# A change to a kernel

A Trainium2 kernel in raw Bass. Each change is traced through the code before it is run; then its result is given, and at the end why.

## The inputs

From the reference program:

~~~python
D_MODEL = 1024
BATCH = 1
SEQ = 256
DEPTH = 2
GRID_W = 64
CTX_LEN = 256
N_MIXERS = 3
MOD_CHUNKS = 6
NORM_EPS = 1e-6
SGU_CHUNK = 128
SGU_WIDTH = 2 * D_MODEL
SGU_GROUPS = 8
SGU_GROUP_DIM = SGU_WIDTH // SGU_GROUPS
POOL_WINDOWS = (2, 4, 8, 16)
POOL_WIDTH = D_MODEL
POOL_GROUPS = len(POOL_WINDOWS)
POOL_GROUP_DIM = POOL_WIDTH // POOL_GROUPS
HEAD_DIM = 128
N_Q_HEADS = D_MODEL // HEAD_DIM
N_KV_HEADS = 2
Q_PER_KV = N_Q_HEADS // N_KV_HEADS
AXIS_DIM = HEAD_DIM // 2
ROPE_THETA = 10000.0
ATTN_BLOCK = 128
PEER_HEADS = 8
PEER_KEYS = 128
PEER_EXPERTS = PEER_KEYS * PEER_KEYS
PEER_TOPK = 16
PEER_QDIM = 256
PEER_HALF = PEER_QDIM // 2
PEER_CHUNK = 128
kernel_name = 'hybrid_diffusion_sgu_pool_gqa_peer'
_drawn_inputs = setup_inputs
def setup_inputs(seed: int = 0) -> dict:
    key = jax.random.key(seed)
    ks = iter(jax.random.split(key, 32))
    def nrm(shape, scale):
        return jax.random.normal(next(ks), shape, jnp.float32) * scale
    d = D_MODEL
    n_sgu = len(range(0, DEPTH, N_MIXERS))
    n_pool = len(range(1, DEPTH, N_MIXERS))
    n_attn = len(range(2, DEPTH, N_MIXERS))
    qkv_w = (N_Q_HEADS + 2 * N_KV_HEADS) * HEAD_DIM
    return {
        'x': nrm((BATCH, SEQ, d), 1.0),
        'c': nrm((BATCH, d), 1.0),
        'ctx': nrm((BATCH, CTX_LEN, d), 1.0),
        'c_ctx': nrm((d,), 1.0),
        'ada_w': nrm((DEPTH, d, MOD_CHUNKS * d), 0.5 * d ** -0.5),
        'ada_b': nrm((DEPTH, MOD_CHUNKS * d), 0.02),
        'norm1_g': 1.0 + nrm((DEPTH, d), 0.05),
        'norm2_g': 1.0 + nrm((DEPTH, d), 0.05),
        'sgu_w_in': nrm((n_sgu, d, 2 * SGU_WIDTH), d ** -0.5),
        'sgu_v_gain': 1.0 + nrm((n_sgu, SGU_WIDTH), 0.05),
        'sgu_w_s': nrm((n_sgu, SGU_GROUPS, SGU_CHUNK, SGU_CHUNK), SGU_CHUNK ** -0.5),
        'sgu_b_s': 1.0 + nrm((n_sgu, SGU_GROUPS, SGU_CHUNK), 0.05),
        'sgu_w_out': nrm((n_sgu, SGU_WIDTH, d), SGU_WIDTH ** -0.5),
        'pool_w_in': nrm((n_pool, d, POOL_WIDTH), d ** -0.5),
        'pool_w_grp': nrm((n_pool, POOL_GROUPS, POOL_GROUP_DIM, POOL_GROUP_DIM), POOL_GROUP_DIM ** -0.5),
        'pool_scale': 1.0 + nrm((n_pool, POOL_WIDTH), 0.05),
        'pool_w_out': nrm((n_pool, POOL_WIDTH, d), POOL_WIDTH ** -0.5),
        'attn_w_qkv': nrm((n_attn, d, qkv_w), d ** -0.5),
        'attn_q_gain': 1.0 + nrm((n_attn, HEAD_DIM), 0.05),
        'attn_k_gain': 1.0 + nrm((n_attn, HEAD_DIM), 0.05),
        'attn_w_o': nrm((n_attn, N_Q_HEADS * HEAD_DIM, d), (N_Q_HEADS * HEAD_DIM) ** -0.5),
        'peer_w_q': nrm((DEPTH, d, PEER_HEADS * PEER_QDIM), d ** -0.5),
        'peer_k1': nrm((DEPTH, PEER_HEADS, PEER_KEYS, PEER_HALF), PEER_HALF ** -0.5),
        'peer_k2': nrm((DEPTH, PEER_HEADS, PEER_KEYS, PEER_HALF), PEER_HALF ** -0.5),
        'peer_u': nrm((DEPTH, PEER_EXPERTS, d), d ** -0.5),
        'peer_v': nrm((DEPTH, PEER_EXPERTS, d), PEER_HEADS ** -0.5),
        'final_gain': 1.0 + nrm((d,), 0.05),
    }
def setup_inputs(seed=0):
    import zlib
    import numpy as np
    out = dict(_drawn_inputs(seed))
    spreads = {}
    factors = {'norm2_g': 2.966, 'sgu_v_gain': 4.01, 'sgu_b_s': 4.168, 'pool_scale': 4.04}
    for name, (base, spread) in spreads.items():
        noise = np.random.default_rng([zlib.crc32(name.encode()), seed]).standard_normal(out[name].shape)
        drawn = base * np.exp(spread * noise) if base else spread * noise
        out[name] = __import__('jax').numpy.asarray(drawn.astype(out[name].dtype))
    for name, factor in factors.items():
        out[name] = (out[name] * factor).astype(out[name].dtype)
    return out
~~~

## The kernel

This version passes the check below. Parts that the changes do not touch are left out, as marked.

~~~python
from contextlib import ExitStack
import concourse.bass as bass
import numpy as np
from concourse import mybir
P = 128
D = 1024
KT = D // P
T = 256
TT = T // P
LAYERS = 2
CHUNKS = 6
EPS = 1e-6
# ... lines 13 to 37 left out
def build(nc, xt_d, c_d, ada_d, adab_d, n1_d, n2_d, fg_d, w_in_d, vg_d, ws_d, bs_d, w_out_d, p_in_d, p_grp_d,
          ps_d, p_out_d, w_q_d, k1_d, k2_d, u_d, v_d, out_d):
# ... lines 40 to 45 left out
    for layer in range(LAYERS):
# ... lines 47 to 50 left out
    with ctx:
        def sb(name, shape, dt=fp32, at=None):
            return (at or ctx).enter_context(nc.sbuf_tensor(name, shape, dt))
        def sem(name):
            return ctx.enter_context(nc.semaphore(name))
        XT = sb("XT", [P, KT, T])
# ... lines 57 to 82 left out
        mod = sb("mod", [P, LAYERS * CHUNKS * KT])
        adab = sb("adab", [P, LAYERS * CHUNKS * KT])
        n1 = sb("n1", [P, LAYERS * KT])
        n2 = sb("n2", [P, LAYERS * KT])
        fg = sb("fg", [P, KT])
# ... lines 88 to 102 left out
        with ExitStack() as mix:
            UV = sb("UV", [P, 32, T], at=mix)
# ... lines 105 to 108 left out
            hf = sb("hf", [P, KT, T], at=mix)
# ... lines 110 to 134 left out
            S = sb("S", [P, TT, 2 * HEADS, KEYS], at=tk)
# ... lines 136 to 152 left out
        O = [ctx.enter_context(nc.psum_tensor(f"O{b}", [P, 512], fp32)) for b in range(2)]
        O23 = ctx.enter_context(nc.psum_tensor("O23", [P, D], fp32))
        O += [O23[:, 0:HALF], O23[:, HALF:]]
# ... lines 156 to 166 left out
        s_hl = sem("s_hl")
        s_sum = sem("s_sum")
        s_query = sem("s_query")
        s_query_sum = sem("s_query_sum")
        s_acc = sem("s_acc")
        s_row = sem("s_row")
        s_cond = sem("s_cond")
        s_filled = sem("s_filled")
        s_shift = sem("s_shift")
        s_raw = [sem(f"s_raw{x}") for x in range(RAW)]
        s_h = sem("s_h")
        s_l0 = sem("s_l0")
        s_l1 = sem("s_l1")
        s_low = sem("s_low")
        s_low_p = sem("s_low_p")
        s_pe = sem("s_pe")
        s_bank_a = sem("s_bank_a")
        s_bank_v = sem("s_bank_v")
        s_res = sem("s_res")
        s_sq = sem("s_sq")
        s_ms = sem("s_ms")
        s_tot = sem("s_tot")
        s_std = sem("s_std")
        s_inv = sem("s_inv")
        s_rstd = sem("s_rstd")
        s_first_l = sem("s_first_l")
        s_unit = sem("s_unit")
        s_fraw = [sem(f"s_fraw{x}") for x in range(9)]
        s_gain = sem("s_gain")
# ... lines 196 to 201 stand in the diff
        s_ssq = sem("s_ssq")
        s_vstd = sem("s_vstd")
        s_vn = sem("s_vn")
        s_mixed = sem("s_mixed")
        s_sv = sem("s_sv")
        s_gf = sem("s_gf")
        s_gH = sem("s_gH")
        s_gL = sem("s_gL")
        s_sc = sem("s_sc")
        s_scc = sem("s_scc")
        s_diff = sem("s_diff")
        s_exp = sem("s_exp")
        s_sel = sem("s_sel")
        s_selT = sem("s_selT")
        s_eq = sem("s_eq")
        s_one = sem("s_one")
        s_grid = sem("s_grid")
        s_gated = sem("s_gated")
        s_gH2 = sem("s_gH2")
        s_gL2 = sem("s_gL2")
        s_oc_a = sem("s_oc_a")
        s_oc_v = sem("s_oc_v")
        s_ot = sem("s_ot")
        s_pooled = sem("s_pooled")
        s_pg = sem("s_pg")
        s_late = sem("s_late")
        s_vstep = sem("s_vstep")
        s_out = sem("s_out")
        block = ctx.enter_context(nc.Block())
        def pool_bank(n):
            return (O[0], O[1], O[2], O[3], ring[2], ring[3], O[0], O[1])[n]
        def gate_bank(g, tt):
            return (ring[0], ring[1], ring[2], ring[3], O[0], O[1], O[2], O[3])[2 * g + tt]
        def score_bank(b, tt):
            return O[2 * (b % 2) + tt]
        def wide_before(layer, t):
            return layer * WIDE_TILES + t - NARROW
        def modcol(layer, chunk, j=0, n=KT):
            at = (layer * CHUNKS + chunk) * KT + j
            return mod[:, at:at + n]
        wsn = sq[:, :, :].rearrange("p a b -> p (a b)").rearrange("p (c n) -> p c n", c=TT)
        MIX_AT = {3: (0, 1), 4: (2, 3), 5: (4, 5), 6: (6, 7), 8: (8, 9), 11: (10, 11), 13: (12, 13), 14: (14, 15)}
        HIGH_AT = {8: (0, 1), 9: (2, 3), 10: (4, 5), 11: (6, 7), 12: (8,), 13: (9, 10), 14: (11,), 15: (12, 13)}
        LOW_AT = {9: (0, 1), 10: (2, 3), 11: (4, 5), 12: (6, 7), 13: (8,), 14: (9, 10), 15: (11,)}
        bias_loads = [(adab[:, :], adab_d), (n1[:, :], n1_d)]
        small_loads = [(n2[:, :], n2_d), (fg[:, :], fg_d), (vg[:, :], vg_d), (ps[:, :], ps_d), (bs[:, :, :], bs_d),
# ... lines 248 to 253 stand in the diff
        U_ADA = (0, 1, 2, 4, 5, 6, 7, 8)
        OUT_LOADS = (6, 7, 9, 10, 11, 12)
        def gate_slot(m):
            return (m - ADA_FRONT + 2) % 6
        ADA_END = 12 * KT
        ADA_SLOTS = tuple(s for s in range(12) if s % 3 < 2)
        OUT_ADA = (1, 1, 1, 1, 1, 1, 0, 0, 1, 1, 0, 1, 1, 2, 0, 0)
        BLOCK_GROUPS = 3
        FRONT_RAW = range(3, 12)
        def raw_count(t):
            skipped = sum(x % RAW == t % RAW for x in FRONT_RAW)
            return 16 * (t // RAW + 1) - (16 * skipped if t >= FRONT_RAW.stop else 0)
        BLOCK_TILES = 4 * BLOCK_GROUPS
        V_LO, V_HI = BAND, 124
        W_V, W_U, W_OUT = BASE["w_v", 0], BASE["w_u", 0], BASE["w_out", 0]
        ACT_EVACS = 32
        QUERY_NARROW, QUERY_WIDE = 3, 13
        ACT_PER_LAYER = QUERY_NARROW + EXP_TILES
        SEARCH = BAND
        NARROW = 4
        WIDE_TILES = EXP_TILES - NARROW
        STEP_US = [1.71 + 1.32 * (n == 10) for n in range(23)]
        STEP_US += [2.38 + 1.5 * (n % 4 == 0) for n in range(16)] + [2.34, 2.34, 0.6, 2.9, 2.6] + [1.81, 2.5, 1.22] * 8 + [2.8]
        SUM_US, TILE_US, FIRST_SUM_US = 0.42, 2.84, 13.0
        SUMS_AFTER = {}
        clock, tile = 0.0, NARROW
        for n, us in enumerate(STEP_US):
            clock += us
# ... lines 282 to 290 left out
        def _(sp):
            def load(src, base, i, s, first=False):
                if not first:
                    sp.wait_ge(s_pe, 4 * i + (base + s - 3))
                tile = src[s] if first else src[ds(4 * i + s, 1)]
                sp.dma_start(raw[s % RAW][:, :], tile).then_inc(s_raw[s % RAW], 16)
            def load_early(m):
                if m >= ADA_FRONT + 4:
                    sp.wait_ge(s_acc, m - 6 + 1)
                sp.dma_start(ada_m[gate_slot(m)][:, :], ada_d[m]).then_inc(s_gates[gate_slot(m)], 16)
            def load_ada(place, m):
                sp.wait_ge(s_acc, m - len(place) + 1)
                sp.dma_start(place[m % len(place)][:, :], ada_d[m]).then_inc(s_ada[m % 4], 16)
            def load_front(n):
                sp.dma_start(ada_f[n][:, :], ada_d[n // 2 + (KT, 0)[n % 2]]).then_inc(s_front[n], 16)
            def load_gate(t):
                if t in FRONT_RAW:
                    if t == FRONT_RAW[-1]:
                        sp.wait_ge(s_acc, 1)
                    sp.dma_start(front_raw[t - 3][:, :], stream_dram["w_v", 0][t]).then_inc(s_fraw[t - 3], 16)
                else:
                    if t >= RAW:
                        sp.wait_ge(s_pe, t - RAW + 1)
                    sp.dma_start(raw[t % RAW][:, :], stream_dram["w_v", 0][t]).then_inc(s_raw[t % RAW], 16)
            def load_ada_v(x, k):
                sp.wait_ge(s_acc, KT * x + (ADA_V0 + k - 3))
                sp.dma_start(ada_v[k % 4][:, :], ada_d[ds(KT * x + (ADA_V0 + k), 1)]).then_inc(s_ada[k % 4], 16)
            sp.dma_start(csT[:, :], c_d).then_inc(s_first, 16)
            sp.dma_start(XT[:, :, :], xt_d).then_inc(s_x, 16)
# ... lines 320 to 330 left out
            for dst, src in small_loads:
                sp.dma_start(dst, src).then_inc(s_small, 16)
# ... lines 333 to 354 left out
            for name, layer, tiles in STREAM[3:]:
                src, base = stream_dram[name, layer], BASE[name, layer]
                done = 0
                if name == "w_q":
                    for s in range(4):
                        load(src, base, 0, s)
                    if layer == 0:
                        sp.wait_ge(s_acc, ADA_U0)
                        sp.dma_start(keys[:, 0], k1_d[0]).then_inc(s_keys, 16)
                        sp.dma_start(keys[:, 1], k2_d[0]).then_inc(s_keys, 16)
                        sp.wait_ge(s_mixed, SGU_FT)
                    else:
                        sp.wait_ge(s_pooled, PG)
                    sp.wait_ge(s_raw[0], raw_count(base))
                    sp.dma_start(spare[:, :], src[4]).then_inc(s_raw[0], 16)
                    for s in range(1, 4):
                        load(src, base, 1, s)
                    done = 8
                if name == "u":
                    with sp.Fori(0, BAND // 4) as i:
                        for s in range(4):
                            load(src, base, i, s)
                    for k in range(KT):
                        for s in range(4):
                            load(src, base, BAND // 4 + k, s)
                        if k == 0:
                            sp.wait_ge(s_sel, layer + 1)
                        load_ada(ada_u, ADA_U[layer] + k)
                    done = BAND + 4 * KT
                if (name, layer) == ("v", 0):
                    with sp.Fori(0, V_LO // 4) as i:
                        for s in range(4):
                            load(src, base, i, s)
                    with sp.Fori(0, (V_HI - V_LO) // 12) as x:
                        for s in range(12):
                            load(src, base, 3 * x + V_LO // 4, s)
                            if s in ADA_SLOTS:
                                load_ada_v(x, ADA_SLOTS.index(s))
                    done = V_HI
# ... lines 394 to 403 stand in the diff
            pool.memset(mean_w[:, :], 1.0 / D).then_inc(s_const, 1)
            pool.memset(eps[:, :], EPS).then_inc(s_const, 1)
            pool.iota(iota[:, :], [[1, KEYS]], base=0, channel_multiplier=0,
                      allow_small_or_imprecise_dtypes=True).then_inc(s_const, 1)
            pool.wait_ge(s_const, 4)
            pool.affine_select(out=ident[:, :], in_=ident[:, :], compare_op=ALU.not_equal, fill=1.0, base=0,
                               pattern=[[-1, P]], channel_multiplier=1).then_inc(s_const, 1)
            def low_second(base, i, s, n=1, place=None):
                pool.wait_ge(s_h, 4 * i + (base + s + 1))
                nc.gpsimd.tensor_tensor(wL[s % RAW][:, HALF:], (place or raw[s % RAW])[:, HALF:],
                                        wH[s % RAW][:, HALF:].bitcast(fp32), ALU.subtract).then_inc(s_l1, n)
            def low_early(s, n=1):
                pool.wait_ge(s_h, W_OUT + s + 1)
                for at in range(0, D, 2 * P):
                    ins = nc.gpsimd.tensor_tensor(wL[s][:, at:at + 2 * P], raw[s][:, at:at + 2 * P],
                                                  wH[s][:, at:at + 2 * P].bitcast(fp32), ALU.subtract)
                ins.then_inc(s_l1, n)
            def low_out(i, s, n=1):
                pool.wait_ge(s_h, 4 * i + (W_OUT + s + 1))
                nc.gpsimd.tensor_tensor(wL[s][:, :], raw[s][:, :], wH[s][:, :].bitcast(fp32), ALU.subtract).then_inc(s_l1, n)
            def front_low(t):
                pool.wait_ge(s_h, t + 1)
                for at in (0, HALF):
                    src = front_raw[t - 3] if t in FRONT_RAW else raw[t % RAW]
                    nc.gpsimd.tensor_tensor(wL[t % RAW][:, at:at + HALF], src[:, at:at + HALF],
                                            wH[t % RAW][:, at:at + HALF].bitcast(fp32), ALU.subtract).then_inc(s_first_l, 1)
            def low_whole(base, i, s):
                pool.wait_ge(s_h, 4 * i + (base + s + 1))
                nc.gpsimd.tensor_tensor(wL[s % RAW][:, :], raw[s % RAW][:, :], wH[s % RAW][:, :].bitcast(fp32),
                                        ALU.subtract).then_inc(s_low_p, 1)
            for layer in range(LAYERS):
                base, end = (0, BASE["p_in", 1])[layer], BASE["u", layer]
                if layer == 0:
                    for t in range(BLOCK_TILES):
                        front_low(t)
                    low_early(0, W_OUT + 1)
                    low_early(1)
                    low_early(2)
                    low_out(0, 3)
                    with pool.Fori(1, 4) as i:
                        for s in range(4):
                            low_out(i, s)
                else:
                    for s in (2, 3):
                        low_second(base, 0, s)
                    pool.wait_ge(s_l1, BASE["w_q", 1] - HALVES[1])
                for t in range(16):
                    low_second(BASE["w_q", layer], 0, t, place=spare if t == 4 else None)
                with pool.Fori(0, SEARCH // 4) as i:
                    for s in range(4):
                        low_whole(end, i, s)
                if layer == 0:
                    low_second(BASE["p_in", 1], 0, 0)
                    low_second(BASE["p_in", 1], 0, 1)
                    pool.wait_ge(s_h, BASE["p_in", 1] + 3)
                    pool.wait_ge(s_acc, ADA_U1)
                    pool.dma_start(UV[:, 0:8, :], p_grp_d).then_inc(s_late, 16)
# ... lines 461 to 466 stand in the diff
                act.wait_ge(s_raw[s % RAW], 16 * i + raw_count(base + s))
                nc.scalar.activation(wH[s % RAW][:, :], (place or raw[s % RAW])[:, :], ACT.Copy).then_inc(s_h, 1)
            def ahead(base, i, s):
                split_high(base, i, s + 3)
            def square(j):
                return nc.scalar.activation(sq[:, j, :], XT[:, j, :], ACT.Square).then_inc(s_sq, 1)
            def root(n):
                for tt in range(TT):
                    act.wait_ge(s_ms, TT * n + tt + 1)
                    nc.scalar.activation(std[:, tt:tt + 1], O[tt][:, 0:1], ACT.Sqrt, bias=eps[:, :]).then_inc(s_std, 1)
            def high_h(n, k):
                act.wait_ge(s_xn, KT * n + k + 1)
                nc.scalar.activation(hH[:, k, :], sq[:, k, :], ACT.Identity,
                                     bias=modcol(n // 2, 3 * (n % 2), k, 1)).then_inc(s_hH, 1)
            def norm(n):
                root(n)
                if n % 2:
                    split_high(BASE["w_q", n // 2], 0, 2)
                if n < NORMS - 1:
                    for k in range(KT):
                        high_h(n, k)
            def gated_high(f, count):
                act.wait_ge(s_gf, count)
                nc.scalar.activation(gH[:, f, :], UV[:, SGU_FT + f, :], ACT.Copy).then_inc(s_gH, 1)
            def warm():
                nc.scalar.activation(tick[:, 6:7], eps[:, :], ACT.Gelu)
            def warm_root():
                nc.scalar.activation(tick[:, 6:7], eps[:, :], ACT.Sqrt)
            for dst, src in bias_loads:
# ... lines 496 to 505 left out
            def front_h(k):
# ... lines 507 to 511 left out
                nc.scalar.activation(sq[:, k, :], sq[:, k, :], ACT.Copy, scale=gs[:, 0, k:k + 1]).then_inc(s_xn, 1)
# ... lines 513 to 517 left out
            def front_high(t):
                if t in FRONT_RAW:
# ... lines 520 to 522 left out
                    nc.scalar.activation(wH[t % RAW][:, :], front_raw[t - 3][:, :], ACT.Copy).then_inc(s_h, 1)
# ... lines 524 to 534 left out
            for x in range(2):
                nc.scalar.activation(cond[:, x * HALF:x * HALF + HALF], O[2 + x][:, :], ACT.Copy).then_inc(s_cond, 1)
            warm()
            for layer in range(LAYERS):
                if layer == 0:
# ... lines 540 to 544 left out
                    def tokens_squared(g):
                        for c in range(TT):
                            act.wait_ge(s_bank_a, 4 + 4 * g + 2 * c + 2)
                            nc.scalar.activation((sq, hf)[c][:, 2 * g:2 * g + 2, :].rearrange("p a b -> p (a b)"),
# ... lines 549 to 561 left out
                    for t in range(16):
# ... lines 563 to 569 left out
                        nc.scalar.activation(UV[:, t, :], ring[t % 4][:, 0:T], ACT.Gelu).then_inc(s_bank_a, 1)
# ... lines 571 to 577 left out
                    for x in range(2):
                        nc.scalar.activation(O[2 + x][:, :], cond[:, x * HALF:x * HALF + HALF], ACT.Copy).then_inc(s_filled, 1)
# ... lines 580 to 590 left out
                else:
                    base = BASE["p_in", 1]
                    def pooled_high(n):
                        act.wait_ge(s_pg, n + 1)
                        f = POOL_ORDER[n]
                        nc.scalar.activation(gH[:, n, :], pool_bank(n)[:, 0:T], ACT.Copy, scale=ps[:, f:f + 1])\
                            .then_inc(s_gH, 1)
                    def tile_out(j):
                        act.wait_ge(s_pe, base + j + 1)
                        nc.scalar.activation(Z[:, POOL_ORDER[j], PAD:PAD + T], ring[j % 4][:, 0:T], ACT.Copy)\
# ... lines 601 to 641 left out
                for t in range(16):
# ... lines 643 to 648 left out
                    if t < QUERY_NARROW:
                        nc.scalar.activation(UV[:, t, :], ring[t % 4][:, 0:T], ACT.Copy).then_inc(s_bank_a, 1)
                    else:
                        nc.scalar.activation(UV[:, t, :], ring[t % 4][:, T:2 * T], ACT.Copy).then_inc(s_query, 1)
                def experts(lo, hi):
                    with act.Fori(lo // 4, hi // 4) as i:
# ... lines 655 to 662 left out
                def search_experts(lo, hi, first=False):
                    with act.Fori(lo // 4, hi // 4) as i:
                        for s in range(4):
# ... lines 666 to 672 left out
                            nc.scalar.activation(R[:, ds(4 * i + s, 1), :], ring[s][:, T:2 * T], ACT.Copy)\
# ... lines 674 to 678 left out
                for t in range(40, 44):
# ... lines 680 to 684 left out
                    nc.scalar.activation(R[:, t, :], ring[t % 4][:, T:2 * T], ACT.Copy).then_inc(s_hl, 1)
# ... lines 686 to 694 left out
                def wide_experts(lo, hi):
                    with act.Fori(lo // 4, hi // 4) as i:
                        for s in range(4):
# ... lines 698 to 701 left out
                            nc.scalar.activation(R[:, ds(4 * i + (BAND + s), 1), :], ring[s][:, T:2 * T], ACT.Copy)\
# ... lines 703 to 709 left out
                def split_gated(i, s, first=False):
                    if not first:
                        act.wait_ge(s_pe, 4 * i + (BASE["v", layer] + s - 3))
                    nc.scalar.activation(gateH[s % 4][:, :], R[:, ds(4 * i + s, 1), :].rearrange("p a t -> p (a t)"),
                                         ACT.Copy).then_inc(s_gH2, 1)
                last = BAND // 4 - 1
                for s in range(4):
# ... lines 717 to 724 left out
                    nc.scalar.activation(R[:, BAND + 4 * last + s, :], ring[s][:, T:2 * T], ACT.Copy).then_inc(s_hl, 1)
# ... lines 726 to 729 left out
                    split_gated(i, s + 3)
                    split_high(base, i, s + 3)
                split_gated(0, 2, first=True)
                last = BAND // 4 - 1
                with act.Fori(0, last) as i:
                    for s in range(4):
                        ahead_gated(i, s)
                ahead_gated(last, 0)
                for s in (1, 2, 3):
                    split_high(base, last, s + 3)
                    if s == 1:
                        act.wait_ge(s_gated, NGRP * (2 * layer + 2))
                    split_gated(last, s + 3)
                with act.Fori(last + 1, 31) as i:
                    for s in range(4):
                        ahead_gated(i, s)
                warm_root()
                ahead_gated(31, 0)
                if layer < LAYERS - 1:
                    for s in (1, 2):
                        ahead(base, 31, s)
                act.wait_ge(s_half, layer + 1)
                for tt in range(TT):
                    nc.scalar.activation(otok[:, tt, 0:512], O[2 * tt][:, :], ACT.Copy).then_inc(s_oc_a, 1)
                act.wait_ge(s_pe, base + EXP_TILES)
                nc.scalar.activation(otok[:, 1, 512:1024], O[3][:, :], ACT.Copy).then_inc(s_oc_a, 1)
                for j in range(KT):
                    act.wait_ge(s_res, KT * layer + j + 1)
                    square(j)
# ... lines 759 to 764 stand in the diff
            def step(ins):
                steps[0] += 1
                ins.then_inc(s_vstep, 1)
                return steps[0]
            def after(n):
                dve.wait_ge(s_vstep, n)
            def low_first(base, i, s, n=1, place=None):
                width = D if base < W_OUT and base + 4 * i + s < W_OUT else HALF
                dve.wait_ge(s_h, 4 * i + (base + s + 1))
                nc.vector.tensor_tensor(wL[s % RAW][:, 0:width], (place or raw[s % RAW])[:, 0:width],
                                        wH[s % RAW][:, 0:width].bitcast(fp32), ALU.subtract).then_inc(s_l0, n)
            def front_low(t):
                dve.wait_ge(s_h, t + 1)
                nc.vector.tensor_tensor(wL[t % RAW][:, :], raw[t % RAW][:, :], wH[t % RAW][:, :].bitcast(fp32),
                                        ALU.subtract).then_inc(s_l0, 4)
            def low_tile(base, i, s):
                dve.wait_ge(s_h, 4 * i + (base + s + 1))
                nc.vector.tensor_tensor(wL[s % RAW][:, :], raw[s % RAW][:, :], wH[s % RAW][:, :].bitcast(fp32),
                                        ALU.subtract).then_inc(s_low, 1)
            def ahead(base, i, s):
                low_first(base, i, s + 2)
            def ahead_whole(base, i, s):
                low_tile(base, i, s + 2)
            def add_ada(tile, at):
                nc.vector.scalar_tensor_tensor(tile[:, :], tile[:, :], 1.0, cond[:, :], ALU.mult, ALU.mult,
                                               accum_out=mod[:, at:at + 1]).then_inc(s_acc, 1)
            def add_ada_psum(tile, at):
                both = O23[:, :]
                nc.vector.scalar_tensor_tensor(tile[:, :], tile[:, :], 1.0, both, ALU.mult, ALU.mult,
# ... lines 794 to 797 left out
            def ada_tile(place, m):
                dve.wait_ge(s_ada[m % 4], 16 * ((m - ADA_U0) // 4 + 1))
                add_ada(place[m % len(place)], m)
            def ada_early(m, psum=False):
                dve.wait_ge(s_gates[gate_slot(m)], 16 * ((m - ADA_FRONT + 2) // 6 + (gate_slot(m) > 1)))
                (add_ada_psum if psum else add_ada)(ada_m[gate_slot(m)], m)
            def modulations(lo_chunk, hi_chunk, norms, unit=None):
                lo, hi = lo_chunk * KT, hi_chunk * KT
                dve.wait_ge(s_acc, hi)
                last = step(nc.vector.tensor_tensor(mod[:, lo:hi], mod[:, lo:hi], adab[:, lo:hi], ALU.add))
                after(last)
                if unit is not None:
                    last = step(nc.vector.tensor_scalar(mod[:, lo:hi], mod[:, lo:hi], unit, None, ALU.mult))
                for m in norms:
                    gain = (n1, n2)[m % 2]
                    last = step(nc.vector.scalar_tensor_tensor(gs[:, m, :], modcol(m // 2, 3 * (m % 2) + 1), 1.0,
                                                               gain[:, m // 2 * KT:m // 2 * KT + KT], ALU.add, ALU.mult))
                after(last)
            def inverse_root(n):
                dve.wait_ge(s_std, TT * (n + 1))
                nc.vector.reciprocal(inv[:, :], std[:, :]).then_inc(s_inv, 1)
            def scaled(n, k):
                nc.vector.scalar_tensor_tensor(sq[:, k, :], XT[:, k, :], gs[:, n, k:k + 1], O[2][:, 0:T], ALU.mult,
                                               ALU.mult).then_inc(s_xn, 1)
            def low_h(n, k):
                dve.wait_ge(s_hH, KT * n + k + 1)
                nc.vector.scalar_tensor_tensor(hL[:, k, :], sq[:, k, :], modcol(n // 2, 3 * (n % 2), k, 1),
                                               hH[:, k, :].bitcast(fp32), ALU.add, ALU.subtract).then_inc(s_hin, 1)
            def norm(n):
# ... lines 827 to 836 stand in the diff
                scaled(n, 1)
                for k in range(KT):
                    low_h(n, k)
                    if k + 2 < KT:
                        scaled(n, k + 2)
                    if k == 3 and n % 2:
                        low_first(BASE["w_q", n // 2], 0, 2)
                    if k == 3 and n == 2:
                        low_first(BASE["p_in", 1], 0, 2)
            def add_square(n, j):
                total = O[1][:, T:2 * T]
                if j < 2:
                    return
                dve.wait_ge(s_sq, KT * n + j)
                if j == 2:
                    after(step(nc.vector.tensor_tensor(total, sq[:, 0, :], sq[:, 1, :], ALU.add)))
                elif j < KT - 1:
                    after(step(nc.vector.tensor_tensor(total, total, sq[:, j - 1, :], ALU.add)))
                else:
                    nc.vector.tensor_tensor(sq[:, KT - 2, :], total, sq[:, KT - 2, :], ALU.add).then_inc(s_tot, 1)
            def residual(layer, chunk, j, bank, half=0):
                return nc.vector.scalar_tensor_tensor(XT[:, j, :], bank[:, half * T:half * T + T],
                                                      modcol(layer, chunk, j, 1), XT[:, j, :], ALU.mult, ALU.add)
            dve.wait_ge(s_const, 5)
            nc.vector.tensor_copy(iota_b[:, :], iota[:, :])
            def window(x):
                return vtok[:, 1, x * T:x * T + T]
            def window_ready(g):
                def ends(row):
# ... lines 866 to 880 left out
            nc.vector.scalar_tensor_tensor(adab[:, KT:2 * KT], adab[:, KT:2 * KT], 1.0, n1[:, 0:KT], ALU.add, ALU.mult)\
                .then_inc(s_unit, 1)
            dve.wait_ge(s_row, 2)
            def rooted(k):
                nc.vector.tensor_tensor(sq[:, k, :], XT[:, k, :], O[1][:, 0:T], ALU.mult).then_inc(s_rooted, 1)
# ... lines 886 to 889 left out
            dve.wait_ge(s_rstd, 1)
# ... lines 891 to 915 left out
            for layer in range(LAYERS):
                if layer == 0:
                    def gate_tile(f):
                        dve.wait_ge(s_mixed, f + 1)
                        g = f // (SGU_FT // SGU_G)
                        nc.vector.scalar_tensor_tensor(
                            hf[:, f % 8, :].rearrange("p (c t) -> p c t", c=TT),
                            O[f % 4][:, 0:T].rearrange("p (c t) -> p c t", c=TT), vg[:, f:f + 1],
                            bs[:, g:g + 1, :].to_broadcast([P, TT, P]), ALU.mult, ALU.add).then_inc(s_sv, 1)
                    def gate_by(f):
                        dve.wait_ge(s_sv, f + 1)
                        dve.wait_ge(s_bank_a, 4 + SGU_FT + f + 1)
                        nc.vector.tensor_tensor(UV[:, SGU_FT + f, :], hf[:, f % 8, :], UV[:, f, :], ALU.mult)\
                            .then_inc(s_gf, 1)
                    def gated_low(f):
                        dve.wait_ge(s_gH, f + 1)
                        nc.vector.tensor_tensor(gL[:, f, :], UV[:, SGU_FT + f, :], gH[:, f, :].bitcast(fp32),
                                                ALU.subtract).then_inc(s_gL, 1)
                    for t in range(16):
# ... lines 935 to 943 left out
                        if t == 1:
# ... lines 945 to 947 left out
                            for c in range(TT):
                                nc.vector.tensor_scalar(wsn[:, c, :], ws[:, :, :].rearrange("p g t -> p (g t)"),
                                                        ssum[:, c:c + 1], None, ALU.mult).then_inc(s_vn, 1)
# ... lines 951 to 980 left out
                else:
                    base = BASE["p_in", 1]
                    W = PAD + T + PAD
                    step(nc.vector.memset(Z[:, :, 0:PAD], 0.0))
                    after(step(nc.vector.memset(Z[:, :, PAD + T:], 0.0)))
                    lev = [hf[:, :, :].rearrange("p a b -> p (a b)")[:, a * 2 * W:(a + 1) * 2 * W]
                           .rearrange("p (c w) -> p c w", c=2) for a in range(2)]
                    def pooled_low(n):
                        dve.wait_ge(s_gH, SGU_FT + n + 1)
                        f = POOL_ORDER[n]
                        nc.vector.scalar_tensor_tensor(gL[:, n, :], pool_bank(n)[:, 0:T], ps[:, f:f + 1],
                                                       gH[:, n, :].bitcast(fp32), ALU.mult, ALU.subtract).then_inc(s_gL, 1)
                    def pool(j):
# ... lines 994 to 998 left out
                        lo, hi, cur = 1, W - 1, 0
                        for m in range(1, g + 1):
                            r = 1 << (m - 1)
                            lo, hi = lo + r, hi - r
                            after(step(nc.vector.tensor_tensor(lev[1 - cur][:, :, lo:hi], lev[cur][:, :, lo - r:hi - r],
                                                               lev[cur][:, :, lo + r:hi + r], ALU.add)))
                            cur = 1 - cur
                        pooled = vtok[:, 0, 2 * g * T:(2 * g + 2) * T].rearrange("p (c t) -> p c t", c=2)
                        after(step(nc.vector.tensor_tensor(pooled, lev[cur][:, :, PAD:PAD + T],
                                                           window(3 + g)[:, None, :].to_broadcast([P, 2, T]), ALU.mult)))
# ... lines 1009 to 1062 left out
                def query_sum(t):
                    dve.wait_ge(s_query, QUERY_WIDE * layer + t - QUERY_NARROW + 1)
                    nc.vector.tensor_tensor(UV[:, t, :], ring[t % 4][:, 0:T], UV[:, t, :], ALU.add).then_inc(s_query_sum, 1)
# ... lines 1066 to 1076 left out
                def topk_step(n):
# ... lines 1078 to 1112 left out
                    elif n < 68:
# ... lines 1114 to 1122 left out
                        elif part == 1:
                            keys_of = top_f[:, tt, :, :].rearrange("p (h s) k -> p h s k", s=2)[:, 4 * hh:4 * hh + 4, side, None, :]
                            m4 = M[:, :, :].rearrange("p (h k) a -> p h k a", h=4)
                            after(step(nc.vector.tensor_tensor(m4, m4, keys_of.to_broadcast([P, 4, TOPK, TOPK]), ALU.mult)))
# ... lines 1127 to 1129 left out
                    else:
# ... lines 1131 to 1134 left out
                        nc.vector.tensor_tensor(sel[:, 2, :, :].rearrange("p t (h k) -> p (t h) k", h=HEADS), b,
                                                zsum[:, :, None].to_broadcast([P, TT * HEADS, TOPK]), ALU.mult)\
# ... lines 1137 to 1150 left out
                def times_gates(i, x, band):
                    dve.wait_ge(s_eq, 2 * i + ((2 * layer + band) * NGRP + x + 1))
                    gates = selG[:, ds(2 * GRP * i + GRP * x, GRP), :, :]
                    nc.vector.tensor_tensor(
                        oneA[x][:, :, :, :].rearrange("p t g (n two) -> p t g n two", two=2),
                        oneE[:, :, None, :].to_broadcast([P, GRP, 2, BAND]).rearrange("p t g (n two) -> p t g n two", two=2),
                        gates[:, :, :, None, :].to_broadcast([P, GRP, 2, BAND // 2, 2]), ALU.mult).then_inc(s_one, 1)
                def multiply(i, x, band):
                    dve.wait_ge(s_grid, 2 * i + ((2 * layer + band) * NGRP + x + 1))
                    r = R[:, band * BAND:(band + 1) * BAND, ds(2 * GRP * i + GRP * x, GRP)]
                    nc.vector.tensor_tensor(r, (O, ring)[band][x][:, :].rearrange("p (t n) -> p n t", t=GRP), r,
                                            ALU.mult).then_inc(s_gated, 1)
# ... lines 1163 to 1194 left out
                for t in SUMS_REST:
                    search_sum(t)
                    if t == 59:
# ... lines 1198 to 1200 left out
                        for a in range(2):
                            step(nc.vector.tensor_copy(selK[:, a, :, :], twice(O[a][:, 0:T])))
                        after(step(nc.vector.tensor_scalar(selG[:, :, 0, :], twice(O[2][:, 0:T]), GATE_UNIT, None, ALU.mult)))
                        after(step(nc.vector.scalar_tensor_tensor(gate_rest[:, :], O[2][:, 0:T], GATE_UNIT, selG[:, :, 0, 0],
                                                                  ALU.mult, ALU.subtract)))
# ... lines 1206 to 1293 left out
                nc.vector.tensor_copy(otok[:, 0, 512:1024], O[1][:, :]).then_inc(s_oc_v, 1)
                for j in range(KT):
                    if j % 2 == 0:
                        dve.wait_ge(s_ot, layer * 4 + j // 2 + 1)
                    residual(layer, 5, j, ring[j // 2], j % 2).then_inc(s_res, 1)
                norm(2 * layer + 2)
        @block.tensor
        def _(pe):
# ... lines 1302 to 1371 left out
            def stage(name, layer, emptied, before, lo=0, hi=None, **made):
                base = BASE[name, layer]
                tiles = {n: t for n, l, t in STREAM}[name]
                with pe.Fori(lo // 4, (tiles if hi is None else hi) // 4) as i:
# ... lines 1376 to 1378 left out
            def mean(n, j):
# ... lines 1380 to 1384 left out
                for tt in range(TT):
                    ins = mm(O[tt][:, 0:P], sq[:, j, tt * P:tt * P + P], mean_w[:, :], start=(j == first), stop=(j == KT - 1))
                    if j == KT - 1:
                        ins.then_inc(s_ms, 1)
            def spread(n, bank=None):
                pe.wait_ge(s_inv, n + 1)
                for tt in range(TT):
                    ins = mm((O[2] if bank is None else bank)[:, tt * P:tt * P + P], inv[:, tt:tt + 1].to_broadcast([P, P]), ident[:, :],
                             start=True, stop=True)
                ins.then_inc(s_rstd, 1)
# ... lines 1395 to 1397 left out
            def mix_tile(f):
# ... lines 1399 to 1402 left out
                for c in range(TT):
                    ins = mm(O[f % 4][:, c * P:c * P + P], vtok[:, c, f * P:f * P + P],
                             wsn[:, c, f // (SGU_FT // SGU_G) * P:f // (SGU_FT // SGU_G) * P + P], start=True, stop=True)
                ins.then_inc(s_mixed, 1)
            def group_product(n):
# ... lines 1408 to 1413 left out
                wg = UV[:, 0:8, :].rearrange("p a b -> p (a b)")
# ... lines 1415 to 1419 left out
            def scores(layer, j):
# ... lines 1421 to 1429 left out
                for tt in range(TT):
                    ins = mm(score_bank(b, tt)[:, j % 4 * P:j % 4 * P + P], UV[:, j, tt * P:tt * P + P],
# ... lines 1432 to 1436 left out
            for k in range(KT):
                ins = mm(O[2 + k // 4][:, k % 4 * P:k % 4 * P + P], csT[:, k:k + 1].to_broadcast([P, P]), ident[:, :],
# ... lines 1439 to 1445 left out
            spread(0, O[1])
            keep_clock(8, ring[2])
            for layer in range(LAYERS):
# ... lines 1449 to 1482 left out
                else:
# ... lines 1484 to 1486 left out
                    def out_blocks(j, lo, hi):
                        for k in range(lo, hi):
# ... lines 1489 to 1496 left out
                        if hi == KT:
# ... lines 1498 to 1516 left out
                    for lo in (4, 6):
                        for j in range(2):
                            out_blocks(j, lo, lo + 2)
# ... lines 1520 to 1525 left out
                keep_clock(4, O[3])
                mean(n, KT - 2)
                mean(n, KT - 1)
                keep_clock(4, O[3])
                spread(n)
# ... lines 1531 to 1557 left out
                def grids(i, x, band):
                    pe.wait_ge(s_one, 2 * i + ((2 * layer + band) * NGRP + x + 1))
                    for t in range(GRP):
                        grid = (O, ring)[band][x][:, t * BAND:(t + 1) * BAND]
# ... lines 1562 to 1572 left out
                def search_tiles(lo, hi, first=False):
                    with pe.Fori(lo // 4, hi // 4) as i:
# ... lines 1575 to 1583 left out
                for a in range(3):
                    for tt in range(TT):
                        ins = nc.tensor.transpose(O[a][:, tt * P:tt * P + P], sel[:, a, tt, :], ident[:, :])
# ... lines 1587 to 1605 left out
                def values(i, s, first=False, last=False):
                    pe.wait_ge(s_gL2, 4 * i + (layer * EXP_TILES + s + 1))
                    pe.wait_ge(s_low, 4 * i + (base - WHOLE[layer] + s + 1))
                    for half in range(2):
                        high = wH[s][:, half * HALF:half * HALF + HALF]
                        low = wL[s][:, half * HALF:half * HALF + HALF]
                        for tt in range(TT):
                            o = O[2 * tt + half]
# ... lines 1614 to 1624 left out
                        pe.wait_ge(s_bank_a, 4 + ACT_EVACS + ACT_PER_LAYER * (layer + 1))
                    grid_step(0, s, 1, first=True)
                with pe.Fori(1, PAIRS - 1) as i:
                    for s in range(4):
                        values(i, s)
                        grid_step(i, s, 1)
                for s in range(4):
                    values(PAIRS - 1, s)
                    grid_step(PAIRS - 1, s, 1, last=True)
                with pe.Fori(PAIRS, 31) as i:
                    for s in range(4):
                        values(i, s)
                for s in range(4):
                    values(31, s, last=(s == 3))
                    if s == 2:
                        pe.wait_ge(s_gated, 2 * NGRP * (layer + 1))
                for j in range(KT):
                    if j == 0:
                        pe.wait_ge(s_oc_a, (TT + 1) * layer + TT)
                    if j == 4:
                        pe.wait_ge(s_oc_a, (TT + 1) * (layer + 1))
                        pe.wait_ge(s_oc_v, layer + 1)
                    for tt in range(TT):
                        ins = nc.tensor.transpose(ring[j // 2][:, (j % 2) * T + tt * P:(j % 2) * T + tt * P + P],
                                                  otok[:, tt, j * P:j * P + P], ident[:, :])
                    if j % 2:
                        ins.then_inc(s_ot, 1)
                for j in range(KT):
                    mean(2 * layer + 2, j)
                if layer == 0:
                    keep_clock(4, O[3])
                spread(2 * layer + 2)
                if layer == 0:
                    keep_clock(6, O[3])
def tiles_of(w, n_in):
    n = w.shape[-1]
    w = w.reshape(n_in, KT, P, n // P, P).transpose(3, 0, 2, 1, 4)
    return np.ascontiguousarray(w.reshape(n // P * n_in, P, KT * P))
def kernel(**inputs):
    import concourse.bacc as bacc
    from concourse.bass_utils import run_bass_kernel_spmd
    a = {k: np.asarray(v) for k, v in inputs.items()}
    def cols(w):
        return np.ascontiguousarray(w.reshape(-1, P).T)
    w_gate = a["sgu_w_in"][0][:, SGU_W:].reshape(4, 2, P, 4, HALF).transpose(0, 3, 2, 1, 4)
    w_gate = np.concatenate([w_gate[:, 0:3].reshape(12, P, KT * P), w_gate[:, 3].reshape(4, P, KT * P)])
    arrays = {
        "xt": np.ascontiguousarray(a["x"][0].reshape(T, KT, P).transpose(2, 1, 0)),
        "c": cols(a["c"]),
        "ada": np.ascontiguousarray(a["ada_w"].reshape(LAYERS, D, CHUNKS, KT, P).transpose(0, 2, 3, 4, 1)
                                    .reshape(LAYERS * CHUNKS * KT, P, D)),
        "adab": cols(a["ada_b"]),
        "n1": cols(a["norm1_g"]),
        "n2": cols(a["norm2_g"]),
        "fg": cols(a["final_gain"]),
        "w_in": np.concatenate([tiles_of(a["sgu_w_in"][0][:, :SGU_W], 1), w_gate]),
        "vg": cols(a["sgu_v_gain"]),
        "ws": np.ascontiguousarray(a["sgu_w_s"][0].transpose(2, 0, 1)),
        "bs": np.ascontiguousarray(np.broadcast_to(a["sgu_b_s"][0], (P, SGU_G, P))),
        "w_out": np.ascontiguousarray(tiles_of(a["sgu_w_out"][0], 2).reshape(KT // 2, 2, 2, P, D)
                                      .transpose(0, 2, 1, 3, 4).reshape(2 * KT, P, D)),
        "p_in": tiles_of(a["pool_w_in"][0], 1)[POOL_ORDER],
        "p_grp": np.ascontiguousarray(
            a["pool_w_grp"][0].reshape(PG, 2, P, 2, P).transpose(2, 0, 3, 1, 4).reshape(P, 8, T)),
        "ps": cols(a["pool_scale"]),
        "p_out": tiles_of(a["pool_w_out"][0].reshape(KT, P, D)[POOL_ORDER].reshape(D, D), 1),
        "w_q": np.stack([tiles_of(a["peer_w_q"][i], 1) for i in range(LAYERS)]),
        "k1": np.ascontiguousarray(a["peer_k1"].transpose(0, 3, 1, 2)),
        "k2": np.ascontiguousarray(a["peer_k2"].transpose(0, 3, 1, 2)),
        "u": np.ascontiguousarray(a["peer_u"].reshape(LAYERS, EXP_TILES, P, KT, P).transpose(0, 1, 4, 3, 2)
                                  .reshape(LAYERS, EXP_TILES, P, KT * P)),
        "v": a["peer_v"].reshape(LAYERS, EXP_TILES, P, D),
# ... lines 1697 to 1704 left out
~~~

## The check

Each version is built for the chip and then run in the instruction-level simulator with its race detector on. The run must end, and the outputs must be finite and agree with the reference within bounds. A version can fail by a data race, a semaphore race, a deadlock, NaN or inf, wrong values, a read of memory that it has not written, or a refusal by the build. The simulator fills memory that was never written with NaN and refuses most reads of bytes that still belong to an earlier tile.

## Change 1, to the kernel above

~~~diff
--- before.py
+++ after.py
@@ -196,6 +196,9 @@
         s_rooted = sem("s_rooted")
         s_xn = sem("s_xn")
         s_hf = sem("s_hf")
+        s_hf_p = sem("s_hf_p")
+        s_gained = sem("s_gained")
+        s_spread = sem("s_spread")
         s_hH = sem("s_hH")
         s_hin = sem("s_hin")
         s_vc = sem("s_vc")
@@ -248,6 +251,8 @@
                        (ws[:, :, :], ws_d)]
         BIAS, SMALL = 16 * len(bias_loads), 16 * len(small_loads)
         NORMS = 2 * LAYERS + 1
+        BY_DVE = 5
+        gained, spread_out = UV[:, 0:KT - BY_DVE, :], UV[:, KT - BY_DVE, :]
         ADA_FRONT, ADA_U0, ADA_V0, ADA_U1 = 2 * KT, 5 * KT, 6 * KT, 11 * KT
         ADA_U = (ADA_U0, ADA_U1)
         U_LOADS = (0, 2, 3, 4, 5, 6, 8, 9, 10, 11, 12, 13)
@@ -394,10 +399,10 @@
                 with sp.Fori(done // 4, tiles // 4) as i:
                     for s in range(4):
                         load(src, base, i, s)
-            for p in range(4):
+            for p, (lo, hi) in enumerate(((0, 2), (2, 4), (4, BY_DVE))):
                 sp.wait_ge(s_hf, p + 1)
-                sp.dma_start(out_d[:, 2 * p:2 * p + 2, :], hf[:, 2 * p:2 * p + 2, :]).then_inc(s_out, 16)
-            sp.wait_ge(s_out, 64)
+                sp.dma_start(out_d[:, lo:hi, :], hf[:, lo:hi, :]).then_inc(s_out, 16)
+            sp.wait_ge(s_out, 80)
         @block.gpsimd
         def _(pool):
             pool.memset(ident[:, :], 0.0).then_inc(s_const, 1)
@@ -461,6 +466,14 @@
                     pool.wait_ge(s_pe, BASE["v", 0] + 116)
                     pool.dma_start(keys[:, 0], k1_d[1]).then_inc(s_late, 16)
                     pool.dma_start(keys[:, 1], k2_d[1]).then_inc(s_late, 16)
+            for k in range(BY_DVE, KT):
+                pool.wait_ge(s_res, KT * (LAYERS - 1) + k + 1)
+                nc.gpsimd.tensor_scalar(gained[:, k - BY_DVE, :], XT[:, k, :], fg[:, k:k + 1], None, ALU.mult)\
+                    .then_inc(s_gained, 1)
+            pool.wait_ge(s_gained, KT - BY_DVE)
+            pool.wait_ge(s_spread, 1)
+            for k in range(BY_DVE, KT):
+                nc.gpsimd.tensor_tensor(hf[:, k, :], gained[:, k - BY_DVE, :], spread_out, ALU.mult).then_inc(s_hf_p, 1)
         @block.scalar
         def _(act):
             def split_high(base, i, s, place=None):
@@ -759,6 +772,11 @@
                 if layer < LAYERS - 1:
                     ahead(base, 31, 3)
                 norm(2 * layer + 2)
+            act.wait_ge(s_rstd, NORMS)
+            nc.scalar.activation(spread_out, O[2][:, 0:T], ACT.Copy).then_inc(s_spread, 1)
+            for lo, hi in ((BY_DVE, BY_DVE + 1), (BY_DVE + 1, KT)):
+                act.wait_ge(s_hf_p, hi - BY_DVE)
+                act.dma_start(out_d[:, lo:hi, :], hf[:, lo:hi, :]).then_inc(s_out, 16)
         @block.vector
         def _(dve):
             steps = [0]
@@ -827,10 +845,10 @@
                 inverse_root(n)
                 dve.wait_ge(s_rstd, n + 1)
                 if n == NORMS - 1:
-                    for k in range(KT):
+                    for k in range(BY_DVE):
                         ins = nc.vector.scalar_tensor_tensor(hf[:, k, :], XT[:, k, :], fg[:, k:k + 1], O[2][:, 0:T], ALU.mult,
                                                              ALU.mult)
-                        if k % 2:
+                        if k % 2 or k == BY_DVE - 1:
                             ins.then_inc(s_hf, 1)
                     return
                 scaled(n, 0)
~~~

### Trace

1. The hunks, in order.
 - New semaphores `s_hf_p`, `s_gained`, `s_spread`.
 - `BY_DVE = 5`; `gained` = `UV[:, 0:3, :]`, `spread_out` = `UV[:, 3, :]`.
 - SP: output DMAs of `hf` go from four pairs to (0,2), (2,4), (4,5); the final wait on `s_out` goes from 64 to 80.
 - GpSimd: after its layer loop, `XT*fg` into `gained` for k = 5, 6, 7, then `gained*spread_out` into `hf[:, k, :]`.
 - ScalarE: after its layer loop, a copy of `O[2][:, 0:T]` to `spread_out`, then two output DMAs, (5,6) and (6,8).
 - VectorE: the last norm loops k over 0..4; `s_hf` increments at odd k or k = 4.

2. Counts of `s_hf`. The line `if k % 2 or k == BY_DVE - 1` fires at k = 1, 3, 4, so it reaches 1, 2, 3. SP waits for p+1 = 1, 2, 3 for columns 0-1, 2-3, 4. Each wait covers exactly the columns sent. Closed by the numbers.

3. Counts of `s_hf_p`, `s_gained` and `s_out`. GpSimd increments `s_gained` three times and waits for `KT - BY_DVE` = 3 before it reads `gained`. It increments `s_hf_p` three times; ScalarE waits for 1 before sending column 5 and for 3 before sending 6:8. `s_out` gets 3·16 from SP and 2·16 from ScalarE, 80 in all, and the only wait is for the full 80. Two queues share that semaphore, but no partial value is waited on, so nobody can take one DMA's partial count for another's. The columns 0:2, 2:4, 4:5, 5:6, 6:8 tile 0..7 once.

4. Can GpSimd read `XT` before the last residual? `pool.wait_ge(s_res, KT * (LAYERS - 1) + k + 1)` asks for 14, 15, 16. VectorE's `residual(layer, 5, j, ...).then_inc(s_res, 1)` in layer 1 gives 8+j+1, so 14 is residual j = 5. This is the count that ScalarE's own `square(j)` wait uses. After that nothing printed writes `XT`. The read of `fg` follows VectorE's chain: `norm` reads `fg` with no wait on `s_small` of its own, so VectorE's wait on the small loads lies earlier, and `s_res` carries it to GpSimd.

5. Is UV free when `gained` is written? UV holds layer 1's queries, read by `scores`, long before the value products. `s_res` at 14 follows `s_ot` at 7, and PE issues its transposes after the last `values`; matmuls finish in program order. So old uses of UV by PE, and the ScalarE and VectorE work that fed it, are ordered. One residue: transposes for j = 6, 7 may still read `otok` while k = 5 is written. Whether `otok` shares bytes with UV[:, 0:3] is decided by the allocation lines left out, so this stays open and carries no verdict. `hf` columns 5..7 are written after `s_spread`, which follows `s_rstd` at 5, the same point at which VectorE used to write them.

6. Operands. GpSimd works only on SBUF: `XT`, `fg`, UV, `hf`, all fp32, with a [P,1] scalar in `tensor_scalar`. It does not touch PSUM; that is why the spread is copied out. ScalarE reads PSUM and writes fp32 to SBUF, which is legal. Cross-core staleness on GpSimd does not arise between `gained` and the product: the wait on `s_gained` at 3 stands there.

7. Can the run hang? `s_rstd` is incremented by `spread` for n = 0..4, reaching NORMS = 5. ScalarE's wait follows `norm(4)`, whose `root` gives `s_std`; VectorE's `inverse_root` gives `s_inv`, PE spreads, `s_rstd` rises. ScalarE then feeds `s_spread`, GpSimd feeds `s_hf_p`, ScalarE sends, SP waits for 80. No cycle appears.

8. The copy of `O[2]` and its neighbours. After `spread(4)` two engines are released by the same increment. ScalarE: `act.wait_ge(s_rstd, NORMS)` then `nc.scalar.activation(spread_out, O[2][:, 0:T], ACT.Copy)`. VectorE: `dve.wait_ge(s_rstd, n + 1)`, with n = 4 also 5, then for k = 0 `scalar_tensor_tensor(hf[:, 0, :], XT[:, 0, :], fg[:, 0:1], O[2][:, 0:T], ...)`, and likewise for k = 1..4. Does anything put one after the other? VectorE does not wait on `s_spread`; only GpSimd does. ScalarE does not wait on `s_hf`; only SP does. So ScalarE's one read and VectorE's five reads of 256 columns, over all 128 partitions, are unordered.

9. Is a pair of reads harmless? The Trainium skill's page on PSUM says no: two different engines on the same bank and 32-partition quadrant at one time raise `PSUM_COLLISION`, ScalarE-read with VectorE-read included, with wrong data to the readers. Bytes do not matter, only bank and quadrant. `O[2]` is `O23[:, 0:HALF]`, 512 fp32 columns, one 2 KiB bank; both engines read columns 0..255 in all four quadrants.

10. Could timing separate them? Both leave on the same `s_rstd` value. VectorE's five operations of 256 elements with a PSUM input occupy the bank through a span of roughly five times a few hundred nanoseconds, and ScalarE's copy starts inside it. Even if one were late, no semaphore records an order. Elsewhere the kernel takes care of this pairing: `query_sum` waits on `s_query` until ScalarE has read the other half of `ring[t % 4]`, and `pooled_low` waits on `s_gH` after ScalarE's read of `pool_bank(n)`. Here the matching wait is missing.

11. Weighing. Counts, operands, liveness and output coverage close. The UV and `otok` overlap is only possible. The unordered ScalarE and VectorE reads of bank `O[2]` hold on every schedule and come first, at the last norm. Values would otherwise be right, so the only route to a pass is a checker that lets two reads of one PSUM bank go by. The forecast is a PSUM bank conflict, reported as a data race.

Verdict before the run: it fails with a data race (chance of passing: 17 in 100).

### Result

The version failed with a data race.

~~~text
PsumBankConflict: PSUM bank conflict (core 0): Activation READ(O23) and the earlier DVE READ(O23) both use PSUM bank 6, partitions 0-31, and nothing orders them: the earlier instruction is DVE instruction #2416 and engine Activation is only synchronized with DVE instructions through #2411.
Prior Instruction I-7754 : DVE TensorScalarPtr out=[dt.float32@hf_set+1024:[[2048, 128], [1, 256]]] in=[dt.float32@XT_set+1024:[[2048, 128], [1, 256]], dt.float32@fg_set+4:[[8, 128], [1, 1]], dt.float32@O23_set:[[1024, 128], [1, 256]]] op0=AluOpType.mult reverse0=False op1=AluOpType.mult reverse1=False apply_transpose=False is_tensor_scalar_addr=False is_scalar_tensor_tensor=True is_tensor_tensor_scan=False negate_second_output=False  update:S[s_hf]++1
Current Instruction I-3622 : ACT Activation wait:S[s_rstd]>=5 out=[dt.float32@UV_set+768:[[8192, 128], [1, 256]]] in=[dt.float32@O23_set:[[1024, 128], [1, 256]], 0, 1, 0] func=ActivationFunctionType.Copy  update:S[s_spread]++1
~~~

## Trying a fix

Steps 8 and 9 found it. Bank 6 of `O23` is `O[2]`; the Activation read is the copy released by `s_rstd` at 5, and DVE #2416, writing `hf_set+1024`, is the k = 1 product. A wait must order the two engines.

~~~diff
--- before.py
+++ after.py
@@ -846,4 +846,5 @@
                 dve.wait_ge(s_rstd, n + 1)
                 if n == NORMS - 1:
+                    dve.wait_ge(s_spread, 1)
                     for k in range(BY_DVE):
                         ins = nc.vector.scalar_tensor_tensor(hf[:, k, :], XT[:, k, :], fg[:, k:k + 1], O[2][:, 0:T], ALU.mult,
~~~

The copy completes before VectorE's first product reads `O[2]`, so all five products are ordered behind it. `s_spread` rises once, to 1, and the copy needs only `s_rstd` at 5, so no cycle arises. GpSimd still gets its operand first. The remaining risk is a hidden fault in GpSimd's products into `hf` or ScalarE's output DMAs, which may not have been reached; their counts and waits close. Chance of passing: 90 in 100.

The patched version passed the check.

The pass confirms that `dve.wait_ge(s_spread, 1)` orders VectorE's five products behind ScalarE's copy; the patched version was not run on a chip. The patch cures the fault. A ScalarE wait for `s_hf` at 3 would give the order too, but GpSimd's products would then also wait for VectorE's. The try's "k = 1 product" is false: the offsets count elements, as `UV_set+768` for `UV[:, 3, :]` shows, so `fg_set+4` and `hf_set+1024` make it k = 4.

## Why change 1 failed

The rule is the Trainium skill's PSUM page: two engines on one bank and 32-partition quadrant at the same time collide, reads against reads included. Before the change VectorE was the only engine to read `O[2]` after the last `spread`, so its wait on `s_rstd` was enough.

On a chip the reads can overlap; the skill page reports error status 1004 and mostly wrong data for colliding readers. This kernel was not run on one.

The trace in hindsight. The forecast was right. Step 8 decided it by finding that both engines leave on `s_rstd` at 5 with no wait between them, and step 9 supplied the bank rule. Recounted: `s_hf` reaches 3, `s_hf_p` 3, `s_out` 80, and the `s_res` waits are 14, 15, 16. Step 10's durations are an estimate; the finding does not need them. Step 5 left the `otok` and UV overlap open because the allocation lines are left out; the patched version keeps the GpSimd writes into `gained`, so its pass shows that the checker has no objection there. Step 4's ordering of `fg` leans on unprinted waits. The failing result settles that the checker does not let these two unordered reads of one bank go by.

To carry over. When a change adds an access by a second engine to a PSUM bank, check that it is ordered against the first engine's accesses to the same bank and 32-partition quadrant, whichever bytes they touch, since two engines' accesses there collide when they run at the same time, reads against reads included.
